# A change to a kernel

A Trainium2 kernel in Tile. Each change is traced through the code before it is run; then its result is given, and at the end why.

## The inputs

From the reference program:

~~~python
D_MODEL = 2048
BATCH = 1
SEQ = 256
DEPTH = 1
N_MEM = 256
RET_HEADS = 8
RET_QK_DIM = 128
RET_V_DIM = 256
D_RET_QK = RET_HEADS * RET_QK_DIM
D_RET_V = RET_HEADS * RET_V_DIM
RET_CHUNK = 128
RNN_WIDTH = D_MODEL
RNN_BLOCKS = 16
RNN_BLOCK = RNN_WIDTH // RNN_BLOCKS
RNN_CONV = 4
RG_C = 8.0
XA_HEADS = 4
XA_HEAD_DIM = D_MODEL // XA_HEADS
D_FF = 5632
FFN_CONV = 3
ROPE_BASE = 10000.0
NORM_EPS = 1e-6
GN_EPS = 1e-5
MAX_POS_OFFSET = 1024
kernel_name = "hybrid_retention_rglru_gated_merge"
~~~

The reference program's inputs, by name, type and shape:

~~~text
x: float32 [1, 256, 2048]
mem: float32 [1, 256, 2048]
positions: int32 [1, 256]
norm_mix_w: float32 [1, 2048]
w_in: float32 [1, 2048, 14336]
ret_gn_w: float32 [1, 2048]
rnn_conv_w: float32 [1, 4, 2048]
rnn_conv_b: float32 [1, 2048]
rg_w_a: float32 [1, 16, 128, 128]
rg_b_a: float32 [1, 2048]
rg_w_x: float32 [1, 16, 128, 128]
rg_b_x: float32 [1, 2048]
rg_lambda: float32 [1, 2048]
w_proj_ret: float32 [1, 2048, 2048]
w_proj_rnn: float32 [1, 2048, 2048]
w_mix_out: float32 [1, 2048, 2048]
norm_xa_w: float32 [1, 2048]
norm_mem_w: float32 [1, 2048]
xa_w_q: float32 [1, 2048, 2048]
xa_w_k: float32 [1, 2048, 2048]
xa_w_v: float32 [1, 2048, 2048]
xa_w_o: float32 [1, 2048, 2048]
norm_ffn_w: float32 [1, 2048]
ffn_w_up: float32 [1, 2048, 11264]
ffn_conv_w: float32 [1, 3, 11264]
ffn_conv_b: float32 [1, 11264]
ffn_w_down: float32 [1, 5632, 2048]
final_norm_w: float32 [2048]
~~~

## The kernel

This version passes the check below.

~~~python
from contextlib import ExitStack
import numpy as np
import concourse.bass as bass
import concourse.tile as tile
from concourse import mybir
from concourse._compat import with_exitstack
F32 = mybir.dt.float32
F32R = mybir.dt.float32r
I32 = mybir.dt.int32
AF = mybir.ActivationFunctionType
ALU = mybir.AluOpType
AX = mybir.AxisListType
P = 128
D = 2048
S = 256
NT = D // P
HEADS = 8
DK = 128
DV = 256
XH = 4
XD = D // XH
FF = 5632
NF = FF // P
BW = 512
KC = 4
KH = 2
RAW_BUFS = 3
PART_BUFS = 6
AHEAD = 2
WARM = 8
URGENT = 5
EPS = 1e-6
GN_EPS = 1e-5
FF_PARTS = [4, 4, 3]
O_Q, O_K, O_V, O_G = 0, 1024, 2048, 4096
O_XR, O_YR, O_GA, O_GB = 6144, 8192, 10240, 12288
C_ID, C_INVF, C_SIGN, C_DEC = 0, 128, 129, 130
C_WIDTH = 130 + HEADS * S
def constants():
    c = np.zeros((P, C_WIDTH), np.float32)
    c[:, C_ID : C_ID + P] = np.eye(P, dtype=np.float32)
    half = DK // 2
    inv = np.float32(10000.0) ** (
        -np.arange(half, dtype=np.float32) * np.float32(2.0) / np.float32(DK)
    )
    c[:, C_INVF] = np.concatenate([inv, inv])
    c[:, C_SIGN] = np.where(np.arange(P) < half, 1.0, -1.0)
    rel = np.arange(S, dtype=np.float64)[None, :] - np.arange(P, dtype=np.float64)[:, None]
    for h in range(HEADS):
        lg = np.log1p(-(2.0 ** (-5.0 - h)))
        dec = np.where(rel >= 0, np.exp(lg * np.maximum(rel, 0.0)), 0.0) * DK**-0.5
        c[:, C_DEC + h * S : C_DEC + (h + 1) * S] = dec
    return c
@with_exitstack
def hybrid_layer(
    ctx: ExitStack,
    tc: tile.TileContext,
    x: bass.AP,
    mem: bass.AP,
    positions: bass.AP,
    w_in: bass.AP,
    rg_w_a: bass.AP,
    rg_w_x: bass.AP,
    w_proj_ret: bass.AP,
    w_proj_rnn: bass.AP,
    w_mix_out: bass.AP,
    xa_w_q: bass.AP,
    xa_w_k: bass.AP,
    xa_w_v: bass.AP,
    xa_w_o: bass.AP,
    ffn_w_up: bass.AP,
    ffn_w_down: bass.AP,
    final_norm_w: bass.AP,
    consts: bass.AP,
    x_t: bass.AP,
    mem_t: bass.AP,
    by_feature: bass.AP,
    out: bass.AP,
):
    nc = tc.nc
    act, dve, pe, pool, sp = nc.scalar, nc.vector, nc.tensor, nc.gpsimd, nc.sync
    cp = ctx.enter_context(tc.tile_pool(name="cp", bufs=1))
    wp = ctx.enter_context(tc.tile_pool(name="wp", bufs=2))
    bp = ctx.enter_context(tc.tile_pool(name="bp", bufs=27))
    tp = ctx.enter_context(tc.tile_pool(name="tp", bufs=10))
    sp_ = ctx.enter_context(tc.tile_pool(name="sp", bufs=2))
    pm = ctx.enter_context(tc.tile_pool(name="pm", bufs=3, space=bass.MemoryType.PSUM))
    px = ctx.enter_context(tc.tile_pool(name="px", bufs=2, space=bass.MemoryType.PSUM))
    count = [0]
    def nm(s):
        count[0] += 1
        return f"{s}_{count[0]}"
    def big(shape, dt=F32, s="b"):
        return bp.tile(shape, dt, tag="big", name=nm(s))
    def tmp(s="t"):
        return tp.tile([P, 2, S], F32, tag="tmp", name=nm(s))
    def acc():
        return pm.tile([P, 2, BW], F32, tag="acc", name=nm("acc"))
    def small(shape=(P, 2, S)):
        return px.tile(list(shape), F32, tag="sm", name=nm("sm"))
    def load_rows(src, c, cs=slice(0, BW), t=None):
        if t is None:
            t = big([P, 2, BW], s="nat")
        rows = src[0].rearrange("(t p) d -> p t d", p=P)
        sp.dma_start(out=t[:, :, cs], in_=rows[:, :, c * BW + cs.start : c * BW + cs.stop])
        return t
    NF2 = 2 * NF
    pa = cp.tile([P, P], F32, name="pa")
    pb = cp.tile([P, 80], F32, name="pb")
    pf = cp.tile([P, 4, NF2], F32, name="pf")
    act.dma_start(out=pa, in_=by_feature[:, 0:P])
    cid = cp.tile([P, C_DEC], F32, name="cid")
    ident = cid[:, C_ID : C_ID + P]
    invf = cid[:, C_INVF : C_INVF + 1]
    sign = cid[:, C_SIGN : C_SIGN + 1]
    ones = cp.tile([P, P], F32, name="ones")
    dve.memset(ones, 1.0)
    mhalf = cp.tile([P, 8], F32, name="mhalf")
    dve.memset(mhalf, -0.5)
    early = sp_.tile([P, 1], F32, tag="pt3", bufs=2, name="early")
    act.activation(early, ones[:, 0:1], AF.Identity, scale=ones[:, 1:2])
    warm = px.tile([P, 2, S], F32, tag="sm", name="warm")
    for _ in range(WARM):
        pe.matmul(warm[:, 0, 0:P], ones, ones, start=True, stop=True)
    w0 = w_in[0]
    plan = []
    for g in range(2):
        for c in (O_Q, O_K):
            plan += [(w0, 0, NT, c + g * BW), (w0, 0, NT, O_V + g * 1024 + (c == O_K) * BW)]
        plan += [(w0, 0, NT, O_G + g * 1024 + b * BW) for b in range(2)]
    for b in range(4):
        plan += [(w0, 0, NT, c + b * BW) for c in (O_XR, O_YR)]
    for c, w in ((O_GB, w_proj_rnn[0]), (O_GA, w_proj_ret[0])):
        for b in range(4):
            plan += [(w0, 0, NT, c + b * BW), (w, 0, NT, b * BW)]
    plan += [(w_mix_out[0], 0, NT, b * BW) for b in range(4)]
    plan += [(w, 0, NT, b * BW) for b in range(4) for w in (xa_w_k[0], xa_w_q[0])]
    plan += [(w, 0, NT, b * BW) for w in (xa_w_v[0], xa_w_o[0]) for b in range(4)]
    b0 = 0
    for nb_ in FF_PARTS:
        for b in range(b0, b0 + nb_):
            plan += [(ffn_w_up[0], 0, NT, c + b * BW) for c in (0, FF)]
        plan += [(ffn_w_down[0], b0 * BW, 4 * nb_, b * BW) for b in range(4)]
        b0 += nb_
    stream = [(w, row + k * P, c) for w, row, nk, c in plan for k in range(0, nk, KC)]
    ahead, taken, gemms = [], [0], [0]
    xin = []
    def load_x(n):
        while len(xin) < n:
            t = big([P, 2, BW], s="nat")
            rows = x[0].rearrange("(t p) d -> p t d", p=P)
            c = len(xin) * BW
            act.dma_start(out=t, in_=rows[:, :, c : c + BW])
            xin.append(t)
    def prefetch(n):
        while len(ahead) < n and taken[0] < len(stream):
            w, row, c = stream[taken[0]]
            taken[0] += 1
            raw = wp.tile([P, KC, BW], F32, tag="raw", bufs=RAW_BUFS, name=nm("raw"))
            src = w[row : row + KC * P, c : c + BW].rearrange("(k p) n -> p k n", p=P)
            first = taken[0] == 1
            if taken[0] <= 4:
                xs.load(2 * taken[0] - 1)
            for a, b in ((0, 1), (1, 2), (2, 4)) if first else ((0, 2), (2, 4)) if taken[0] <= 3 else ((0, 4),):
                sp.dma_start(out=raw[:, a:b, :], in_=src[:, a:b, :])
                if a == 0 and taken[0] <= 4:
                    xs.load(2 * taken[0])
            if first:
                sp.dma_start(out=cid, in_=consts[:, 0:C_DEC])
                sp.dma_start(out=pb, in_=by_feature[:, P : P + 80])
                sp.dma_start(out=pf.rearrange("p a n -> p (a n)"), in_=by_feature[:, P + 80 :])
            parts = []
            for k in range(0, KC, KH):
                if taken[0] <= 4:
                    xs[2 * (taken[0] - 1) + k // KH]
                hi = wp.tile([P, KH, BW], F32R, tag="hi", bufs=PART_BUFS, name=nm("hi"))
                lo = wp.tile([P, KH, BW], F32R, tag="lo", bufs=PART_BUFS, name=nm("lo"))
                for cs in (slice(k, k + 1), slice(k + 1, k + 2)) if first and k == 0 else (slice(k, k + KH),):
                    ds = slice(cs.start - k, cs.stop - k)
                    if first and k == 0:
                        dve.tensor_copy(hi[:, ds], raw[:, cs, :])
                    else:
                        act.copy(hi[:, ds], raw[:, cs, :])
                    dve.tensor_tensor(
                        out=lo[:, ds], in0=raw[:, cs, :], in1=hi[:, ds].bitcast(F32), op=ALU.subtract
                    )
                parts.append((hi, lo))
            ahead.append(((row, c), parts))
            if taken[0] >= 4:
                load_x(min(4, 2 * (taken[0] - 3)))
    pending, step = [], [0]
    def later(n, fn):
        pending.append((step[0] + n + 1, fn))
    def chunks(nk, w, row, c):
        w_, row_, nk_, c_ = plan[gemms[0]]
        assert (row_, nk_, c_) == (row, nk, c) and w_.tensor is w.tensor, (gemms[0], row, nk, c)
        gemms[0] += 1
        for k in range(0, nk, KC):
            prefetch(1)
            (r_, c_), parts = ahead.pop(0)
            assert (r_, c_) == (row + k * P, c)
            prefetch(AHEAD)
            yield k, parts
            step[0] += 1
            due = [p for p in pending if p[0] <= step[0]]
            pending[:] = [p for p in pending if p[0] > step[0]]
            for _, fn in due:
                fn()
    def gemm_t(w, row, st, nk, col):
        accs = [acc(), acc()]
        first = gemms[0] == 0
        phase = 0
        for k0, parts in chunks(nk, w, row, col):
            last = k0 + KC >= nk
            for pr in range(2):
                if first and k0 == 0:
                    runs = [[(t, kk, j) for t in (0, 1)] for kk in range(KC) for j in range(2)]
                else:
                    if k0 == 0:
                        phase = 0
                    elif last:
                        phase = 1
                    runs = [[(t, kk, j) for j in range(2) for kk in range(KC)] for t in (phase, 1 - phase)]
                    phase = 1 - phase
                for t, kk, j in (r for run in runs for r in run):
                    k = k0 + kk
                    sx = st[k // 2][:, k % 2, :]
                    part = parts[kk // KH][t][:, kk % KH, (2 * pr + j) * P : (2 * pr + j + 1) * P]
                    a = accs[pr][:, j, :]
                    if t == 1:
                        a, sx = a[:, S:BW], sx[:, 0:S]
                    pe.matmul(
                        a, part, sx, start=k == 0 and t == 0, stop=k == nk - 1 and t == 0, skip_group_check=True
                    )
                if pr == 0 and not last:
                    st[(k0 + KC) // 2 + 1]
        return accs
    def products_n(o, sx, hi, lo, tt, start, stop):
        h = sx[:, tt * P : (tt + 1) * P]
        l = sx[:, S + tt * P : S + (tt + 1) * P]
        pe.matmul(o, h, hi, start=start, stop=False)
        pe.matmul(o, l, hi, start=False, stop=False)
        pe.matmul(o, h, lo, start=False, stop=stop)
    def gemm_n(w, row, st, nk, col):
        a = acc()
        for k0, parts in chunks(nk, w, row, col):
            for tt in range(2):
                for kk in range(KC):
                    k = k0 + kk
                    hi, lo = (t[:, kk % KH, :] for t in parts[kk // KH])
                    products_n(a[:, tt, :], st[k // 2][:, k % 2, :], hi, lo, tt, k == 0, k == nk - 1)
        return a
    def product(o, l, r, start, stop):
        for i, (a, b) in enumerate(((l[0], r[0]), (l[0], r[1]), (l[1], r[0]))):
            pe.matmul(o, a, b, start=start and i == 0, stop=stop and i == 2, skip_group_check=True)
    def halves(t, j, cs=slice(0, S)):
        return t[:, j, cs], t[:, j, S + cs.start : S + cs.stop]
    def transposed(rows):
        for k in range(0, rows.shape[2], 2 * P):
            t = small()
            for j in range(2):
                for tt in range(2):
                    pe.transpose(
                        t[:, j, tt * P : (tt + 1) * P], rows[:, tt, k + j * P : k + (j + 1) * P], ident
                    )
            yield t
    def joined(a, s="j"):
        c = tmp("c")
        o = tmp(s)
        with tc.high_priority(URGENT):
            act.copy(c, a[:, :, S:BW])
            dve.tensor_tensor(out=o, in0=a[:, :, 0:S], in1=c, op=ALU.add)
        return o
    def split_pair(src, scale=None):
        t = big([P, 2, BW], F32R, s="s")
        if scale is None:
            act.copy(t[:, :, 0:S], src)
            dve.tensor_tensor(out=t[:, :, S:BW], in0=src, in1=t[:, :, 0:S].bitcast(F32), op=ALU.subtract)
        else:
            act.mul(t[:, :, 0:S], src, scale)
            dve.scalar_tensor_tensor(
                out=t[:, :, S:BW], in0=src, scalar=scale, in1=t[:, :, 0:S].bitcast(F32),
                op0=ALU.mult, op1=ALU.subtract,
            )
        return t
    def split_rows(a, r):
        hi, lo = (big([P, 2, BW], F32R, s="v") for _ in range(2))
        for tt in range(2):
            c = r[:, tt : tt + 1]
            act.mul(hi[:, tt, :], a[:, tt, :], c)
            dve.scalar_tensor_tensor(
                out=lo[:, tt, :], in0=a[:, tt, :], scalar=c, in1=hi[:, tt, :].bitcast(F32),
                op0=ALU.mult, op1=ALU.subtract,
            )
        return hi, lo
    def split_cols(src, wcol):
        t = big([P, 2, BW], F32R, s="s")
        for j in range(2):
            act.activation(t[:, j, 0:S], src[:, j, :], AF.Identity, scale=wcol(j))
            dve.scalar_tensor_tensor(
                out=t[:, j, S:BW], in0=src[:, j, :], scalar=wcol(j), in1=t[:, j, 0:S].bitcast(F32),
                op0=ALU.mult, op1=ALU.subtract,
            )
        return t
    half_rs0 = cp.tile([P, 2], F32, name="half_rs0")
    def col(t, base):
        return lambda i: t[:, base + i : base + i + 1]
    p_mix, p_cb = col(pa, 0), col(pa, 80)
    def p_cw(i, t):
        return pa[:, 16 + i * 16 + t : 17 + i * 16 + t]
    p_xa, p_mem, p_ffn = (col(pb, b) for b in (32, 48, 64))
    def spread_tokens(r):
        diag = tmp("diag")
        bc = small((P, S))
        for tt in range(2):
            dve.tensor_scalar_mul(diag[:, 0, tt * P : (tt + 1) * P], ident, r[:, tt : tt + 1])
            pe.matmul(
                bc[:, tt * P : (tt + 1) * P], ones, diag[:, 0, tt * P : (tt + 1) * P], start=True, stop=True
            )
        act.copy(rsb, bc)
    def rsqrt_small(ap, n, scale, eps):
        v = sp_.tile([P, n], F32, tag="rv", bufs=4, name=nm("rv"))
        dve.tensor_scalar(out=v, in0=ap, scalar1=scale, scalar2=eps, op0=ALU.mult, op1=ALU.add)
        o = sp_.tile([P, n], F32, tag="ro", bufs=5, name=nm("ro"))
        pool.tensor_tensor(out=o, in0=v, in1=mhalf[:, 0:n], op=ALU.pow)
        return o
    class Pairs(list):
        def __init__(self, src, wcol):
            self.src, self.wcol, self.raw = src, wcol, []
        def load(self, n, eng=None):
            while len(self.raw) < n:
                k2 = len(self.raw)
                t = tmp("xt")
                (eng or sp).dma_start(out=t, in_=self.src[:, 2 * k2 : 2 * k2 + 2, :])
                self.raw.append(t)
        def __getitem__(self, i):
            while len(self) <= i:
                k2 = len(self)
                self.load(min(NT // 2, k2 + 3))
                self.append(split_cols(self.raw[k2], lambda j: self.wcol(2 * k2 + j)))
            return list.__getitem__(self, i)
    xs = Pairs(x_t, p_mix)
    qacc = gemm_t(w0, 0, xs, NT, O_Q)
    posi = big([P, S], I32, s="posi")
    sp.dma_start(out=posi, in_=positions[0].partition_broadcast(P))
    def rms(rows, pin=False):
        ss = sp_.tile([P, 2, 4], F32, tag="ss0", name=nm("ss"))
        for c in range(4):
            for tt in range(2):
                junk = tp.tile([P, BW], F32, tag="tmp", name=nm("junk"))
                i = act.activation(junk, rows[c][:, tt, :], AF.Square, accum_out=ss[:, tt, c : c + 1])
                if pin:
                    tc.keep_in_program_order(i)
        var = sp_.tile([P, 2], F32, tag="var", name=nm("var"))
        dve.tensor_reduce(out=var, in_=ss, axis=AX.X, op=ALU.add)
        return rsqrt_small(var, 2, 1.0 / D, EPS)
    rs0 = rms(xin, pin=True)
    dve.tensor_scalar_mul(half_rs0, rs0, 0.5)
    rsb = cp.tile([P, S], F32, name="rsb")
    spread_tokens(rs0)
    rsb2 = rsb[:, None, :].to_broadcast([P, 2, S])
    def scaled(a, s):
        z = joined(a, s)
        dve.tensor_tensor(out=z, in0=z, in1=rsb2, op=ALU.mult)
        return z
    half_gn = pb[:, 16:32]
    dve.tensor_scalar_mul(half_gn, half_gn, 0.5)
    TWO_PI = 2.0 * np.pi
    C1 = 6.28125
    C2 = float(np.float32(np.round((TWO_PI - C1) * 2.0**17) / 2.0**17))
    C3 = TWO_PI - C1 - C2
    MAGIC = 12582912.0
    cos = cp.tile([P, S], F32, name="cos")
    sin = cp.tile([P, S], F32, name="sin")
    ang, turns, red = (tmp("rot")[:, 0, :] for _ in range(3))
    dve.tensor_copy(ang, posi)
    dve.tensor_scalar_mul(ang, ang, invf)
    dve.tensor_scalar(out=turns, in0=ang, scalar1=1.0 / TWO_PI, scalar2=MAGIC, op0=ALU.mult, op1=ALU.add)
    dve.tensor_scalar_add(turns, turns, -MAGIC)
    dve.scalar_tensor_tensor(out=red, in0=turns, scalar=-C1, in1=ang, op0=ALU.mult, op1=ALU.add)
    dve.scalar_tensor_tensor(out=red, in0=turns, scalar=-C2, in1=red, op0=ALU.mult, op1=ALU.add)
    dve.scalar_tensor_tensor(out=red, in0=turns, scalar=-C3, in1=red, op0=ALU.mult, op1=ALU.add)
    dve.tensor_scalar(out=red, in0=red, scalar1=3.1415925, scalar2=-3.1415925, op0=ALU.min, op1=ALU.max)
    act.activation(sin, red, AF.Sin)
    dve.scalar_tensor_tensor(out=ang, in0=red, scalar=-1.0, in1=red, op0=ALU.mult, op1=ALU.max)
    dve.tensor_scalar(out=ang, in0=ang, scalar1=-1.0, scalar2=float(np.pi / 2), op0=ALU.mult, op1=ALU.add)
    act.activation(cos, ang, AF.Sin)
    dve.scalar_tensor_tensor(out=sin, in0=sin, scalar=sign, in1=rsb, op0=ALU.mult, op1=ALU.mult)
    dve.tensor_tensor(out=cos, in0=cos, in1=rsb, op=ALU.mult)
    def rotated(a):
        o = []
        cb = cos[:, None, :].to_broadcast([P, 2, S])
        for pr in range(2):
            q = joined(a[pr], "q")
            ta, tb = tmp("ta"), tmp("tb")
            dve.tensor_tensor(out=ta, in0=q, in1=cb, op=ALU.mult)
            for lo_, hi_ in ((0, 64), (64, 128)):
                dve.tensor_tensor(
                    out=tb[lo_:hi_], in0=q[64 - lo_ : 128 - lo_],
                    in1=sin[64 - lo_ : 128 - lo_, None, :].to_broadcast([64, 2, S]), op=ALU.mult,
                )
            dve.tensor_add(ta, ta, tb)
            o.append(split_pair(ta))
        return o
    ret = []
    def finish_head(g, hh, raw):
        for t in transposed(raw):
            ret.append(split_cols(t, lambda j: half_gn[:, g * 8 + hh * 2 + j : g * 8 + hh * 2 + j + 1]))
    def retain(g, qr, kr, vs, dec, gates):
        stats = sp_.tile([P, 8, 2], F32, tag="mv", name=nm("mv"))
        raws = []
        def scores(hh):
            sc = small((P, 384))
            k, q = kr[hh // 2], qr[hh // 2]
            product(sc[:, 0:S], halves(k, hh % 2, slice(0, P)), halves(q, hh % 2), True, True)
            late = slice(P, S)
            product(sc[:, S : S + P], halves(k, hh % 2, late), halves(q, hh % 2, late), True, True)
            pr_ = tp.tile([P, 384], F32, tag="pret", bufs=2, name=nm("pret"))
            dve.tensor_tensor(out=pr_[:, 0:S], in0=sc[:, 0:S], in1=dec[:, hh, :], op=ALU.mult)
            dve.tensor_tensor(out=pr_[:, S:384], in0=sc[:, S:384], in1=dec[:, hh, 0:P], op=ALU.mult)
            phi, plo = (tp.tile([P, 384], F32R, tag="tmp", name=nm("ps")) for _ in range(2))
            act.copy(phi, pr_)
            dve.tensor_tensor(out=plo, in0=pr_, in1=phi.bitcast(F32), op=ALU.subtract)
            later(0, lambda: values(hh, phi, plo))
        def values(hh, phi, plo):
            vc = slice((hh % 2) * DV, (hh % 2 + 1) * DV)
            v0, v1 = ([t[:, tt, vc] for t in vs[hh // 2]] for tt in range(2))
            p0, p1, p2 = ([t[:, c * P : (c + 1) * P] for t in (phi, plo)] for c in range(3))
            ro = small()
            product(ro[:, 0, :], p0, v0, True, True)
            product(ro[:, 1, :], p1, v0, True, False)
            product(ro[:, 1, :], p2, v1, False, True)
            bn = sp_.tile([P, 2, 6], F32, tag="bn", name=nm("bn"))
            rc = tmp("rc")
            act.copy(rc, ro)
            for tt in range(2):
                dve.bn_stats(out=bn[:, tt, :], in_=rc[:, tt, :])
                dve.bn_aggr(out=stats[:, 2 * hh + tt, :], in_=bn[:, tt, :])
            raws.append(rc)
            if hh == 3:
                normalise()
        def normalise():
            rstd = rsqrt_small(stats[:, :, 1], 8, 1.0, GN_EPS).rearrange("p (h t) -> p h t", t=2)
            for tt in range(2):
                dve.tensor_scalar_mul(rstd[:, :, tt], rstd[:, :, tt], rs0[:, tt : tt + 1])
            for hh in range(4):
                for tt in range(2):
                    y = raws[hh][:, tt, :]
                    dve.scalar_tensor_tensor(
                        out=y, in0=y, scalar=stats[:, 2 * hh + tt, 0:1],
                        in1=gates[hh // 2][:, tt, (hh % 2) * DV : (hh % 2 + 1) * DV],
                        op0=ALU.subtract, op1=ALU.mult,
                    )
                    act.mul(y, y, rstd[:, hh, tt : tt + 1])
                later(1 + hh // 2, lambda hh=hh: finish_head(g, hh, raws[hh]))
        for hh in range(4):
            later(hh, lambda hh=hh: scores(hh))
    for g in range(2):
        dec = big([P, 4, S], s="dec")
        vs, turned = [], []
        for b, o in enumerate((O_Q, O_K)):
            a = qacc if g == b == 0 else gemm_t(w0, 0, xs, NT, o + g * BW)
            if b == 0:
                sp.dma_start(
                    out=dec,
                    in_=consts[:, C_DEC + g * 4 * S : C_DEC + (g + 1) * 4 * S].rearrange("p (h s) -> p h s", s=S),
                )
            if g > 0:
                turned.append(rotated(a))
            v = gemm_n(w0, 0, xs, NT, O_V + g * 1024 + b * BW)
            if g == 0:
                turned.append(rotated(a))
            vs.append(split_rows(v, rs0))
        qr, kr = turned
        gates = []
        for b in range(2):
            a = gemm_n(w0, 0, xs, NT, O_G + g * 1024 + b * BW)
            t = big([P, 2, BW], s="gate")
            for tt in range(2):
                act.activation(t[:, tt, :], a[:, tt, :], AF.Tanh, scale=half_rs0[:, tt : tt + 1])
            dve.scalar_tensor_tensor(out=t, in0=t, scalar=1.0, in1=a, op0=ALU.add, op1=ALU.mult)
            gates.append(t)
        retain(g, qr, kr, vs, dec, gates)
    lam = pb[:, 0:16]
    def sm16(s):
        return cp.tile([P, 16], F32, name=s)
    lt = tmp("lt")
    l_abs, l_z, l_s, l_s2, l_p = (lt[:, 0, 16 * i : 16 * i + 16] for i in range(5))
    dve.scalar_tensor_tensor(out=l_abs, in0=lam, scalar=-1.0, in1=lam, op0=ALU.mult, op1=ALU.max)
    act.activation(l_z, l_abs, AF.Exp, scale=-1.0)
    dve.tensor_scalar_add(l_s, l_z, 2.0)
    dve.reciprocal(l_s, l_s)
    dve.tensor_mul(l_s, l_s, l_z)
    dve.tensor_mul(l_s2, l_s, l_s)
    dve.memset(l_p, 2.0 / 17.0)
    for i in range(7, -1, -1):
        dve.tensor_mul(l_p, l_p, l_s2)
        dve.tensor_scalar_add(l_p, l_p, 2.0 / (2 * i + 1))
    dve.tensor_mul(l_p, l_p, l_s)
    dve.tensor_scalar(out=l_z, in0=lam, scalar1=-1.0, scalar2=0.0, op0=ALU.mult, op1=ALU.max)
    dve.tensor_add(l_p, l_p, l_z)
    half_c, neg_half_c, half_ba, half_bx = (sm16(f"h{i}") for i in range(4))
    dve.tensor_scalar_mul(half_c, l_p, 4.0)
    dve.tensor_scalar_mul(neg_half_c, l_p, -4.0)
    dve.tensor_scalar_mul(half_ba, pa[:, 96:112], 0.5)
    dve.tensor_scalar_mul(half_bx, pa[:, 112:128], 0.5)
    K0 = float(np.sqrt(2.0 / np.pi))
    rnn = []
    def recur(b, rgw, xr, gl):
        aa, tt_, ti = big([P, 4, S], s="aa"), big([P, 4, S], s="tt"), big([P, 4, S], s="ti")
        for j in range(4):
            t = 4 * b + j
            c1 = slice(t, t + 1)
            gp = small()
            for i in range(2):
                pe.matmul(gp[:, i, :], rgw[:, i, j, :], xr[:, j, :], start=True, stop=True)
            tr = tp.tile([P, S], F32, tag="tr", bufs=2, name=nm("tr"))
            act.activation(tr, gp[:, 0, :], AF.Tanh, scale=0.5, bias=half_ba[:, c1])
            act.activation(ti[:, j, :], gp[:, 1, :], AF.Tanh, scale=0.5, bias=half_bx[:, c1])
            act.activation(aa[:, j, :], tr, AF.Exp, scale=neg_half_c[:, c1], bias=neg_half_c[:, c1])
            act.activation(tt_[:, j, :], tr, AF.Tanh, scale=half_c[:, c1], bias=half_c[:, c1])
        for pr in range(2):
            cs = slice(2 * pr, 2 * pr + 2)
            a2 = tmp("a2")
            dve.tensor_tensor(out=a2, in0=aa[:, cs, :], in1=aa[:, cs, :], op=ALU.mult)
            dve.scalar_tensor_tensor(
                out=tt_[:, cs, :], in0=a2, scalar=1.0, in1=tt_[:, cs, :], op0=ALU.add, op1=ALU.mult
            )
        act.activation(tt_, tt_, AF.Sqrt, scale=0.25)
        dve.scalar_tensor_tensor(out=ti, in0=ti, scalar=1.0, in1=xr, op0=ALU.add, op1=ALU.mult)
        dve.tensor_tensor(out=ti, in0=ti, in1=tt_, op=ALU.mult)
        for j in range(4):
            dve.tensor_tensor_scan(
                out=xr[:, j, :], data0=aa[:, j, :], data1=ti[:, j, :], initial=0.0, op0=ALU.mult, op1=ALU.add
            )
        for pr in range(2):
            o = tmp("rn")
            cs = slice(2 * pr, 2 * pr + 2)
            dve.tensor_tensor(out=o, in0=xr[:, cs, :], in1=gl[:, cs, :], op=ALU.mult)
            rnn.append(split_pair(o, 0.5))
    for b in range(4):
        rgw = big([P, 2, 4, P], s="rgw")
        for i, src in enumerate((rg_w_a, rg_w_x)):
            sp.dma_start(out=rgw[:, i], in_=src[0, 4 * b : 4 * b + 4].rearrange("g i j -> i g j"))
        xr = big([P, 4, S], s="xr")
        for pr, a in enumerate(gemm_t(w0, 0, xs, NT, O_XR + b * BW)):
            z = scaled(a, "xz")
            for j in range(2):
                t = 4 * b + 2 * pr + j
                y = xr[:, 2 * pr + j, :]
                act.activation(y, z[:, j, :], AF.Identity, scale=p_cw(3, t), bias=p_cb(t))
                for s in range(1, 4):
                    dve.scalar_tensor_tensor(
                        out=y[:, s:S], in0=z[:, j, 0 : S - s], scalar=p_cw(3 - s, t), in1=y[:, s:S],
                        op0=ALU.mult, op1=ALU.add,
                    )
        gl = big([P, 4, S], s="gl")
        for pr, a in enumerate(gemm_t(w0, 0, xs, NT, O_YR + b * BW)):
            y = scaled(a, "yz")
            y2, th = tmp("y2"), tmp("yt")
            act.activation(y2, y, AF.Square)
            dve.tensor_scalar(out=y2, in0=y2, scalar1=0.044715 * K0, scalar2=K0, op0=ALU.mult, op1=ALU.add)
            dve.tensor_tensor(out=y2, in0=y2, in1=y, op=ALU.mult)
            act.activation(th, y2, AF.Tanh)
            dve.scalar_tensor_tensor(
                out=gl[:, 2 * pr : 2 * pr + 2, :], in0=th, scalar=1.0, in1=y, op0=ALU.add, op1=ALU.mult
            )
        later(0, lambda a=(b, rgw, xr, gl): recur(*a))
    def gated(c0, w, st, b):
        sig = []
        for a in gemm_t(w0, 0, xs, NT, c0 + b * BW):
            z = scaled(a, "gz")
            t = tp.tile([P, 2, S], F32, tag="sig", bufs=4, name=nm("sig"))
            act.activation(t, z, AF.Tanh, scale=0.5)
            sig.append(t)
        res = []
        for pr, a in enumerate(gemm_t(w, 0, st, NT, b * BW)):
            z = joined(a, "pz")
            res.append((sig[pr], z))
        return res
    mb = []
    for b in range(4):
        o = big([P, 4, S], s="mb")
        for pr, (s_, z) in enumerate(gated(O_GB, w_proj_rnn[0], rnn, b)):
            dve.scalar_tensor_tensor(
                out=o[:, 2 * pr : 2 * pr + 2, :], in0=s_, scalar=1.0, in1=z, op0=ALU.add, op1=ALU.mult
            )
        mb.append(o)
    merged = []
    for b in range(4):
        for pr, (s_, z) in enumerate(gated(O_GA, w_proj_ret[0], ret, b)):
            m = tmp("m")
            dve.scalar_tensor_tensor(out=m, in0=s_, scalar=1.0, in1=z, op0=ALU.add, op1=ALU.mult)
            dve.tensor_add(m, m, mb[b][:, 2 * pr : 2 * pr + 2, :])
            merged.append(split_pair(m, 0.5))
    hrow = [load_rows(x, c) for c in range(4)]
    mnat = [load_rows(mem, c) for c in range(4)]
    ms = Pairs(mem_t, p_mem)
    def residual(w, st, out, wcol, steps=None):
        ss = sp_.tile([P, 2, 4], F32, tag="ss0", name=nm("ss"))
        for b in range(4):
            if steps:
                steps(b)
            h = hrow[b]
            dve.tensor_add(h, h, gemm_n(w, 0, st, NT, b * BW))
            squares(h, ss, b)
            for pr in range(2):
                later(pr, lambda b=b, pr=pr: turn(b, pr, out, wcol))
        return ss
    def turn(b, pr, out, wcol):
        for t in transposed(hrow[b][:, :, pr * S : (pr + 1) * S]):
            out.append(split_cols(t, lambda j: wcol(4 * b + 2 * pr + j)))
    def squares(y, ss, i):
        for tt in range(2):
            square(y[:, tt, :], ss[:, tt, i : i + 1])
    def square(y, o):
        junk = tp.tile([P, BW], F32, tag="tmp", name=nm("junk"))
        act.activation(junk[:, 0 : y.shape[1]], y, AF.Square, accum_out=o)
    def rstd_rows(ss):
        var = sp_.tile([P, 2], F32, tag="var", name=nm("var"))
        dve.tensor_reduce(out=var, in_=ss, axis=AX.X, op=ALU.add)
        return rsqrt_small(var, 2, 1.0 / D, EPS)
    rsms = []
    def memory_steps(b):
        if b == 1:
            rsms.append(rms(mnat))
            later(3, lambda: spread_tokens(rsms[0]))
        if b == 3:
            ms.load(2)
            later(0, lambda: ms[0])
            later(1, lambda: ms[1])
    h1s = []
    ss1 = residual(w_mix_out[0], merged, h1s, p_xa, memory_steps)
    lscale = sp_.tile([P, 2], F32, tag="ls", name="lscale")
    dve.tensor_scalar_mul(lscale, rstd_rows(ss1), float(XD**-0.5))
    pTs = []
    def softmax(q, k):
        lg = small()
        for tt in range(2):
            for i in range(4):
                product(
                    lg[:, tt, :], halves(q[i // 2], i % 2, slice(tt * P, (tt + 1) * P)),
                    halves(k[i // 2], i % 2), i == 0, i == 3,
                )
        mx, nb, sm, rsm = (sp_.tile([P, 2], F32, tag=f"sx{i}", name=nm("sx")) for i in range(4))
        dve.tensor_reduce(out=mx, in_=lg, axis=AX.X, op=ALU.max)
        dve.scalar_tensor_tensor(out=nb, in0=mx, scalar=-1.0, in1=lscale, op0=ALU.mult, op1=ALU.mult)
        pr_ = tmp("prob")
        for tt in range(2):
            c1 = slice(tt, tt + 1)
            act.activation(
                pr_[:, tt, :], lg[:, tt, :], AF.Exp, scale=lscale[:, c1], bias=nb[:, c1], accum_out=sm[:, c1]
            )
        dve.reciprocal(rsm, sm)
        for tt in range(2):
            dve.tensor_scalar_mul(pr_[:, tt, :], pr_[:, tt, :], rsm[:, tt : tt + 1])
        later(1, lambda: transpose_probs(pr_))
    def transpose_probs(pr_):
        t = small()
        for kt in range(2):
            for tt in range(2):
                pe.transpose(t[:, kt, tt * P : (tt + 1) * P], pr_[:, tt, kt * P : (kt + 1) * P], ident)
        pT = tp.tile([P, 2, S], F32, tag="sig", bufs=4, name=nm("pT"))
        act.copy(pT, t)
        pTs.append(pT)
    for b in range(XH):
        ks = []
        for a in gemm_t(xa_w_k[0], 0, ms, NT, b * BW):
            z = joined(a, "kz")
            dve.tensor_tensor(out=z, in0=z, in1=rsb2, op=ALU.mult)
            ks.append(split_pair(z))
        qs = [split_pair(joined(a, "qz")) for a in gemm_t(xa_w_q[0], 0, h1s, NT, b * BW)]
        later(0, lambda a=(qs, ks): softmax(*a))
    osp = []
    def attend(b, v):
        phi, plo = (tp.tile([P, 2, S], F32R, tag="tmp", name=nm("ps")) for _ in range(2))
        act.copy(phi, pTs[b])
        dve.tensor_tensor(out=plo, in0=pTs[b], in1=phi.bitcast(F32), op=ALU.subtract)
        for pr in range(2):
            o = small()
            for j in range(2):
                cs = slice((2 * pr + j) * P, (2 * pr + j + 1) * P)
                for kt in range(2):
                    product(
                        o[:, j, :], [t[:, kt, cs] for t in v], (phi[:, kt, :], plo[:, kt, :]), kt == 0, kt == 1
                    )
            oc = tmp("oc")
            act.copy(oc, o)
            osp.append(split_pair(oc))
    for b in range(XH):
        v = split_rows(gemm_n(xa_w_v[0], 0, ms, NT, b * BW), rsms[0])
        later(0, lambda b=b, v=v: attend(b, v))
    h2s = []
    ss2 = residual(xa_w_o[0], osp, h2s, p_ffn)
    rs2 = rstd_rows(ss2)
    later(1, lambda: spread_tokens(rs2))
    def conv_up(c0, b, dst):
        for pr, a in enumerate(gemm_t(ffn_w_up[0], 0, h2s, NT, c0 + b * BW)):
            z = scaled(a, "uz")
            for j in range(2):
                t = c0 // P + 4 * b + 2 * pr + j
                y = dst[:, 2 * pr + j, :]
                act.activation(y, z[:, j, :], AF.Identity, scale=pf[:, 2, t : t + 1], bias=pf[:, 3, t : t + 1])
                for s in range(1, 3):
                    dve.scalar_tensor_tensor(
                        out=y[:, s:S], in0=z[:, j, 0 : S - s], scalar=pf[:, 2 - s, t : t + 1], in1=y[:, s:S],
                        op0=ALU.mult, op1=ALU.add,
                    )
    def down(b0, hid, b, final):
        n = len(hid) * 2
        h = hrow[b]
        if not final or b < 3:
            a = gemm_n(ffn_w_down[0], b0 * BW, hid, n, b * BW)
            dve.tensor_add(h, h, a)
            if final:
                finish(b)
            return
        accs = [acc(), acc()]
        parts = [p for _, ps in chunks(n, ffn_w_down[0], b0 * BW, b * BW) for p in ps]
        for tt in range(2):
            for c in range(2):
                cs = slice(c * S, (c + 1) * S)
                for k in range(n):
                    hi, lo = (t[:, k % KH, cs] for t in parts[k // KH])
                    products_n(accs[c][:, tt, 0:S], hid[k // 2][:, k % 2, :], hi, lo, tt, k == 0, k == n - 1)
                dve.tensor_add(h[:, tt, cs], h[:, tt, cs], accs[c][:, tt, 0:S])
                square(h[:, tt, cs], ss3[:, tt, b + c : b + c + 1])
            part = sp_.tile([P, 1], F32, tag="pt3", bufs=2, name=nm("pt3"))
            dve.tensor_reduce(out=part, in_=ss3[:, tt, 0:4], axis=AX.X, op=ALU.add)
            dve.tensor_scalar(out=part, in0=part, scalar1=1.0 / D, scalar2=EPS, op0=ALU.mult, op1=ALU.add)
            r = rsqrt_small(ss3[:, tt, 4:5], 1, 1.0 / D, part)
            for c in (3, 0, 1, 2):
                y = hrow[c][:, tt, :]
                if c == 3:
                    dve.scalar_tensor_tensor(
                        out=y, in0=y, scalar=r, in1=wfin[1][:, 1, :], op0=ALU.mult, op1=ALU.mult
                    )
                elif c == 1:
                    dve.tensor_scalar_mul(y, y, r)
                else:
                    act.mul(y, y, r)
                sp.dma_start(out=out[0, tt * P : (tt + 1) * P, c * BW : (c + 1) * BW], in_=y)
    ss3 = sp_.tile([P, 2, 5], F32, tag="ss3", bufs=1, name="ss3")
    def finish(b):
        for tt in range(2):
            y = hrow[b][:, tt, :]
            square(y, ss3[:, tt, b : b + 1])
            dve.tensor_tensor(out=y, in0=y, in1=wfin[b // 2][:, b % 2, :], op=ALU.mult)
    b0 = 0
    for part, nb_ in enumerate(FF_PARTS):
        final = part == len(FF_PARTS) - 1
        hid = []
        for b in range(b0, b0 + nb_):
            gt, vl = big([P, 4, S], s="fg"), big([P, 4, S], s="fv")
            conv_up(0, b, gt)
            conv_up(FF, b, vl)
            for pr in range(2):
                cs = slice(2 * pr, 2 * pr + 2)
                th, o = tmp("ft"), tmp("fo")
                act.activation(th, gt[:, cs, :], AF.Tanh, scale=0.5)
                dve.scalar_tensor_tensor(out=o, in0=th, scalar=1.0, in1=gt[:, cs, :], op0=ALU.add, op1=ALU.mult)
                dve.tensor_tensor(out=o, in0=o, in1=vl[:, cs, :], op=ALU.mult)
                hid.append(split_pair(o, 0.5))
        if final:
            wfin = []
            for i in range(2):
                t = big([P, 2, BW], s="wf")
                sp.dma_start(
                    out=t.rearrange("p a n -> p (a n)"),
                    in_=final_norm_w[i * 1024 : (i + 1) * 1024].partition_broadcast(P),
                )
                wfin.append(t)
        for b in range(4):
            down(b0, hid, b, final)
        b0 += nb_
_INS = [
    "x", "mem", "positions", "w_in", "rg_w_a", "rg_w_x", "w_proj_ret", "w_proj_rnn", "w_mix_out",
    "xa_w_q", "xa_w_k", "xa_w_v", "xa_w_o", "ffn_w_up", "ffn_w_down", "final_norm_w",
]
_BY_FEATURE = [
    "norm_mix_w", "rnn_conv_w", "rnn_conv_b", "rg_b_a", "rg_b_x",
    "rg_lambda", "ret_gn_w", "norm_xa_w", "norm_mem_w", "norm_ffn_w", "ffn_conv_w", "ffn_conv_b",
]
def kernel(**inputs):
    import concourse.bacc as bacc
    from concourse.bass_utils import run_bass_kernel_spmd
    nc = bacc.Bacc("TRN2", target_bir_lowering=False, num_devices=1, dynamic_dma_scratch_size=1024)
    arrays, args = {}, []
    given = {name: np.ascontiguousarray(inputs[name]) for name in _INS}
    given["consts"] = constants()
    for name in ("x", "mem"):
        by_feature = given[name][0].T.reshape(NT, P, S)
        given[name + "_t"] = np.ascontiguousarray(by_feature.transpose(1, 0, 2))
    columns = [np.asarray(inputs[name]).reshape(-1, P).T for name in _BY_FEATURE]
    given["by_feature"] = np.ascontiguousarray(np.concatenate(columns, axis=1))
    for name, a in given.items():
        arrays[f"in_{name}"] = a
        args.append(
            nc.dram_tensor(f"in_{name}", a.shape, mybir.dt.from_np(a.dtype), kind="ExternalInput").ap()
        )
    args.append(nc.dram_tensor("out_0", (1, S, D), F32, kind="ExternalOutput").ap())
    with tile.TileContext(nc) as tc:
        hybrid_layer(tc, *args)
    res = run_bass_kernel_spmd(nc, [arrays], core_ids=[0])
    return res.results[0]["out_0"]
~~~

## The check

Each version is built for the chip and then run in the instruction-level simulator with its race detector on. The run must end, and the outputs must be finite and agree with the reference within bounds. A version can fail by a data race, a semaphore race, a deadlock, NaN or inf, wrong values, a read of memory that it has not written, or a refusal by the build. The simulator fills memory that was never written with NaN and refuses most reads of bytes that still belong to an earlier tile. Tile gives a tile its slot at its first write; tiles of one tag take their slots in the order in which the code first writes them, while other ready work may be reordered; a deadlock over slots is found when the kernel is built. The race detector takes semaphore waits and drains, with what follows from them, as order. Queue order serves between TensorE's matmuls and transposes, except in the row-tile case below; on another engine it does not order a compute instruction's write after an earlier compute instruction's read, whatever the distance. It also counts as data races, when nothing orders them, two engines on one PSUM bank and 32-partition quadrant, reads included; two matmuls from different row tiles of one tiling mode into one bank and quadrant; and two Pool instructions in which different Q7 cores both read or both write the same 16 partitions, the cores being counted from each operand's start partition. A wait on an engine's compute instruction covers its earlier compute instructions. Most reads of SBUF or PSUM bytes last written under another tensor's name are refused, padding included.

## Change 1, to the kernel above

~~~diff
--- before.py
+++ after.py
@@ -108,7 +108,7 @@
     pa = cp.tile([P, P], F32, name="pa")
     pb = cp.tile([P, 80], F32, name="pb")
     pf = cp.tile([P, 4, NF2], F32, name="pf")
-    act.dma_start(out=pa, in_=by_feature[:, 0:P])
+    act.dma_start(out=pa[:, 0:16], in_=by_feature[:, 0:16])
     cid = cp.tile([P, C_DEC], F32, name="cid")
     ident = cid[:, C_ID : C_ID + P]
     invf = cid[:, C_INVF : C_INVF + 1]
@@ -166,6 +166,7 @@
                 if a == 0 and taken[0] <= 4:
                     xs.load(2 * taken[0])
             if first:
+                sp.dma_start(out=pa[:, 16:P], in_=by_feature[:, 16:P])
                 sp.dma_start(out=cid, in_=consts[:, 0:C_DEC])
                 sp.dma_start(out=pb, in_=by_feature[:, P : P + 80])
                 sp.dma_start(out=pf.rearrange("p a n -> p (a n)"), in_=by_feature[:, P + 80 :])
@@ -212,17 +213,16 @@
         phase = 0
         for k0, parts in chunks(nk, w, row, col):
             last = k0 + KC >= nk
-            for pr in range(2):
-                if first and k0 == 0:
-                    runs = [[(t, kk, j) for t in (0, 1)] for kk in range(KC) for j in range(2)]
-                else:
-                    if k0 == 0:
-                        phase = 0
-                    elif last:
-                        phase = 1
-                    runs = [[(t, kk, j) for j in range(2) for kk in range(KC)] for t in (phase, 1 - phase)]
-                    phase = 1 - phase
-                for t, kk, j in (r for run in runs for r in run):
+            tiles = [(kk, j) for j in range(2) for kk in range(KC)]
+            if first and k0 == 0:
+                runs = [[(t, pr, kk, j) for t in (0, 1)] for pr in range(2) for kk in range(KC) for j in range(2)]
+            elif last:
+                runs = [[(t, pr, kk, j) for kk, j in tiles] for pr in range(2) for t in (1 - pr, pr)]
+            else:
+                runs = [[(t, pr, kk, j) for pr in range(2) for kk, j in tiles] for t in (phase, 1 - phase)]
+                phase = 1 - phase
+            for i, run in enumerate(runs):
+                for t, pr, kk, j in run:
                     k = k0 + kk
                     sx = st[k // 2][:, k % 2, :]
                     part = parts[kk // KH][t][:, kk % KH, (2 * pr + j) * P : (2 * pr + j + 1) * P]
@@ -232,7 +232,7 @@
                     pe.matmul(
                         a, part, sx, start=k == 0 and t == 0, stop=k == nk - 1 and t == 0, skip_group_check=True
                     )
-                if pr == 0 and not last:
+                if i + 1 == len(runs) // 2 and not last:
                     st[(k0 + KC) // 2 + 1]
         return accs
     def products_n(o, sx, hi, lo, tt, start, stop):
@@ -327,11 +327,16 @@
     class Pairs(list):
         def __init__(self, src, wcol):
             self.src, self.wcol, self.raw = src, wcol, []
-        def load(self, n, eng=None):
+        def load(self, n):
             while len(self.raw) < n:
                 k2 = len(self.raw)
                 t = tmp("xt")
-                (eng or sp).dma_start(out=t, in_=self.src[:, 2 * k2 : 2 * k2 + 2, :])
+                src = self.src[:, 2 * k2 : 2 * k2 + 2, :]
+                if k2 == 0 and self is xs:
+                    sp.dma_start(out=t[:, 0, :], in_=src[:, 0, :])
+                    act.dma_start(out=t[:, 1, :], in_=src[:, 1, :])
+                else:
+                    sp.dma_start(out=t, in_=src)
                 self.raw.append(t)
         def __getitem__(self, i):
             while len(self) <= i:
@@ -357,7 +362,6 @@
     rs0 = rms(xin, pin=True)
     dve.tensor_scalar_mul(half_rs0, rs0, 0.5)
     rsb = cp.tile([P, S], F32, name="rsb")
-    spread_tokens(rs0)
     rsb2 = rsb[:, None, :].to_broadcast([P, 2, S])
     def scaled(a, s):
         z = joined(a, s)
@@ -365,28 +369,31 @@
         return z
     half_gn = pb[:, 16:32]
     dve.tensor_scalar_mul(half_gn, half_gn, 0.5)
+    cos = cp.tile([P, S], F32, name="cos")
+    sin = cp.tile([P, S], F32, name="sin")
     TWO_PI = 2.0 * np.pi
     C1 = 6.28125
     C2 = float(np.float32(np.round((TWO_PI - C1) * 2.0**17) / 2.0**17))
     C3 = TWO_PI - C1 - C2
     MAGIC = 12582912.0
-    cos = cp.tile([P, S], F32, name="cos")
-    sin = cp.tile([P, S], F32, name="sin")
-    ang, turns, red = (tmp("rot")[:, 0, :] for _ in range(3))
-    dve.tensor_copy(ang, posi)
-    dve.tensor_scalar_mul(ang, ang, invf)
-    dve.tensor_scalar(out=turns, in0=ang, scalar1=1.0 / TWO_PI, scalar2=MAGIC, op0=ALU.mult, op1=ALU.add)
-    dve.tensor_scalar_add(turns, turns, -MAGIC)
-    dve.scalar_tensor_tensor(out=red, in0=turns, scalar=-C1, in1=ang, op0=ALU.mult, op1=ALU.add)
-    dve.scalar_tensor_tensor(out=red, in0=turns, scalar=-C2, in1=red, op0=ALU.mult, op1=ALU.add)
-    dve.scalar_tensor_tensor(out=red, in0=turns, scalar=-C3, in1=red, op0=ALU.mult, op1=ALU.add)
-    dve.tensor_scalar(out=red, in0=red, scalar1=3.1415925, scalar2=-3.1415925, op0=ALU.min, op1=ALU.max)
-    act.activation(sin, red, AF.Sin)
-    dve.scalar_tensor_tensor(out=ang, in0=red, scalar=-1.0, in1=red, op0=ALU.mult, op1=ALU.max)
-    dve.tensor_scalar(out=ang, in0=ang, scalar1=-1.0, scalar2=float(np.pi / 2), op0=ALU.mult, op1=ALU.add)
-    act.activation(cos, ang, AF.Sin)
-    dve.scalar_tensor_tensor(out=sin, in0=sin, scalar=sign, in1=rsb, op0=ALU.mult, op1=ALU.mult)
-    dve.tensor_tensor(out=cos, in0=cos, in1=rsb, op=ALU.mult)
+    def tables():
+        spread_tokens(rs0)
+        ang, turns, red = (tmp("rot")[:, 0, :] for _ in range(3))
+        dve.tensor_copy(ang, posi)
+        dve.tensor_scalar_mul(ang, ang, invf)
+        dve.tensor_scalar(out=turns, in0=ang, scalar1=1.0 / TWO_PI, scalar2=MAGIC, op0=ALU.mult, op1=ALU.add)
+        dve.tensor_scalar_add(turns, turns, -MAGIC)
+        dve.scalar_tensor_tensor(out=red, in0=turns, scalar=-C1, in1=ang, op0=ALU.mult, op1=ALU.add)
+        dve.scalar_tensor_tensor(out=red, in0=turns, scalar=-C2, in1=red, op0=ALU.mult, op1=ALU.add)
+        dve.scalar_tensor_tensor(out=red, in0=turns, scalar=-C3, in1=red, op0=ALU.mult, op1=ALU.add)
+        dve.tensor_scalar(out=red, in0=red, scalar1=3.1415925, scalar2=-3.1415925, op0=ALU.min, op1=ALU.max)
+        act.activation(sin, red, AF.Sin)
+        dve.scalar_tensor_tensor(out=ang, in0=red, scalar=-1.0, in1=red, op0=ALU.mult, op1=ALU.max)
+        dve.tensor_scalar(out=ang, in0=ang, scalar1=-1.0, scalar2=float(np.pi / 2), op0=ALU.mult, op1=ALU.add)
+        act.activation(cos, ang, AF.Sin)
+        dve.scalar_tensor_tensor(out=sin, in0=sin, scalar=sign, in1=rsb, op0=ALU.mult, op1=ALU.mult)
+        dve.tensor_tensor(out=cos, in0=cos, in1=rsb, op=ALU.mult)
+    later(1, tables)
     def rotated(a):
         o = []
         cb = cos[:, None, :].to_broadcast([P, 2, S])
@@ -566,33 +573,24 @@
                 out=gl[:, 2 * pr : 2 * pr + 2, :], in0=th, scalar=1.0, in1=y, op0=ALU.add, op1=ALU.mult
             )
         later(0, lambda a=(b, rgw, xr, gl): recur(*a))
-    def gated(c0, w, st, b):
-        sig = []
-        for a in gemm_t(w0, 0, xs, NT, c0 + b * BW):
-            z = scaled(a, "gz")
-            t = tp.tile([P, 2, S], F32, tag="sig", bufs=4, name=nm("sig"))
-            act.activation(t, z, AF.Tanh, scale=0.5)
-            sig.append(t)
-        res = []
-        for pr, a in enumerate(gemm_t(w, 0, st, NT, b * BW)):
-            z = joined(a, "pz")
-            res.append((sig[pr], z))
-        return res
-    mb = []
+    def gated(c0, w, st, b, o):
+        a = gemm_n(w0, 0, xs, NT, c0 + b * BW)
+        t = tp.tile([P, 2, BW], F32, tag="sig", bufs=2, name=nm("sig"))
+        for tt in range(2):
+            act.activation(t[:, tt, :], a[:, tt, :], AF.Tanh, scale=half_rs0[:, tt : tt + 1])
+        z = gemm_n(w, 0, st, NT, b * BW)
+        dve.scalar_tensor_tensor(out=o, in0=t, scalar=1.0, in1=z, op0=ALU.add, op1=ALU.mult)
+        return o
+    merged = []
+    def turn_merged(m, pr):
+        for t in transposed(m[:, :, pr * S : (pr + 1) * S]):
+            merged.append(split_pair(t, 0.5))
+    mb = [gated(O_GB, w_proj_rnn[0], rnn, b, big([P, 2, BW], s="mb")) for b in range(4)]
     for b in range(4):
-        o = big([P, 4, S], s="mb")
-        for pr, (s_, z) in enumerate(gated(O_GB, w_proj_rnn[0], rnn, b)):
-            dve.scalar_tensor_tensor(
-                out=o[:, 2 * pr : 2 * pr + 2, :], in0=s_, scalar=1.0, in1=z, op0=ALU.add, op1=ALU.mult
-            )
-        mb.append(o)
-    merged = []
-    for b in range(4):
-        for pr, (s_, z) in enumerate(gated(O_GA, w_proj_ret[0], ret, b)):
-            m = tmp("m")
-            dve.scalar_tensor_tensor(out=m, in0=s_, scalar=1.0, in1=z, op0=ALU.add, op1=ALU.mult)
-            dve.tensor_add(m, m, mb[b][:, 2 * pr : 2 * pr + 2, :])
-            merged.append(split_pair(m, 0.5))
+        m = gated(O_GA, w_proj_ret[0], ret, b, big([P, 2, BW], s="m"))
+        dve.tensor_add(m, m, mb[b])
+        for pr in range(2):
+            later(pr, lambda m=m, pr=pr: turn_merged(m, pr))
     hrow = [load_rows(x, c) for c in range(4)]
     mnat = [load_rows(mem, c) for c in range(4)]
     ms = Pairs(mem_t, p_mem)
@@ -633,7 +631,7 @@
     ss1 = residual(w_mix_out[0], merged, h1s, p_xa, memory_steps)
     lscale = sp_.tile([P, 2], F32, tag="ls", name="lscale")
     dve.tensor_scalar_mul(lscale, rstd_rows(ss1), float(XD**-0.5))
-    pTs = []
+    pTs, done = [], [0]
     def softmax(q, k):
         lg = small()
         for tt in range(2):
@@ -660,9 +658,12 @@
         for kt in range(2):
             for tt in range(2):
                 pe.transpose(t[:, kt, tt * P : (tt + 1) * P], pr_[:, tt, kt * P : (kt + 1) * P], ident)
-        pT = tp.tile([P, 2, S], F32, tag="sig", bufs=4, name=nm("pT"))
+        if done[0] == len(pTs):
+            two = tp.tile([P, 2, BW], F32, tag="sig", bufs=2, name=nm("pT"))
+            pTs.extend(two[:, i, :].rearrange("p (k s) -> p k s", s=S) for i in range(2))
+        pT = pTs[done[0]]
+        done[0] += 1
         act.copy(pT, t)
-        pTs.append(pT)
     for b in range(XH):
         ks = []
         for a in gemm_t(xa_w_k[0], 0, ms, NT, b * BW):
@@ -723,8 +724,13 @@
                 for k in range(n):
                     hi, lo = (t[:, k % KH, cs] for t in parts[k // KH])
                     products_n(accs[c][:, tt, 0:S], hid[k // 2][:, k % 2, :], hi, lo, tt, k == 0, k == n - 1)
-                dve.tensor_add(h[:, tt, cs], h[:, tt, cs], accs[c][:, tt, 0:S])
-                square(h[:, tt, cs], ss3[:, tt, b + c : b + c + 1])
+                y = h[:, tt, cs]
+                dve.tensor_add(y, y, accs[c][:, tt, 0:S])
+                junk = tp.tile([P, S], F32, tag="tr", bufs=2, name=nm("junk"))
+                dve.scalar_tensor_tensor(
+                    out=junk, in0=y, scalar=1.0, in1=y, op0=ALU.mult, op1=ALU.mult,
+                    accum_out=ss3[:, tt, b + c : b + c + 1],
+                )
             part = sp_.tile([P, 1], F32, tag="pt3", bufs=2, name=nm("pt3"))
             dve.tensor_reduce(out=part, in_=ss3[:, tt, 0:4], axis=AX.X, op=ALU.add)
             dve.tensor_scalar(out=part, in0=part, scalar1=1.0 / D, scalar2=EPS, op0=ALU.mult, op1=ALU.add)
@@ -739,7 +745,8 @@
                     dve.tensor_scalar_mul(y, y, r)
                 else:
                     act.mul(y, y, r)
-                sp.dma_start(out=out[0, tt * P : (tt + 1) * P, c * BW : (c + 1) * BW], in_=y)
+                queue = act if c == 2 else sp
+                queue.dma_start(out=out[0, tt * P : (tt + 1) * P, c * BW : (c + 1) * BW], in_=y)
     ss3 = sp_.tile([P, 2, 5], F32, tag="ss3", bufs=1, name="ss3")
     def finish(b):
         for tt in range(2):
~~~

### Trace

1. Hunks in order.
 - `pa` load split: columns 0:16 stay on the act queue, columns 16:128 go to sp inside the `first` branch of `prefetch`.
 - `gemm_t`: loops over `pr` and `t` regrouped; PSUM tag `acc`, start/stop flags, place of the `st[...]` touch.
 - `Pairs.load`: `eng` dropped; the first x tile comes as two DMAs.
 - `spread_tokens(rs0)` and the rope tables move into `tables`, deferred by `later(1, tables)`; touches `rsb`, `cos`, `sin`, tag `tmp`, tag `sm`.
 - `gated` becomes token-major with `gemm_n`; `sig` becomes 2 slots of [P,2,BW]; `merged` is filled by `turn_merged`; `m` uses tag `big`.
 - `pTs`: two heads share a `sig` tile.
 - `down`: the square moves to DVE with `accum_out`, junk in tag `tr`.
 - Output DMA for c == 2 moves to act.

2. `pa`. Is any column read before its writer? `p_mix = col(pa, 0)` is read with indices 0..15, inside the act-loaded part. Columns 16.. are read by `p_cw` (16..79), `p_cb` (80..95), `half_ba` and `half_bx` (96..127). All of those are traced after `qacc = gemm_t(...)`, whose first `prefetch` issues `pa[:, 16:P]`. The pieces tile 0..128 exactly, and Tile puts the waits on the DMAs.

3. First x tile. `t[:, 0, :]` and `t[:, 1, :]` cover both halves of the tile, each [P, S]. `split_cols` reads both, so it waits on both DMAs. `self is xs` is evaluated only when `load` runs, after `xs` is bound. Remaining calls are `xs.load(n)`, `self.load(...)` and `ms.load(2)`; none passes `eng`.

4. `gemm_t`, first trip of the first GEMM. `runs` has 2*4*2 = 16 entries, pr outermost; each does t=0 then t=1 for one (pr, kk, j). At k=0, t=0 the start matmul writes all 512 columns of bank j of accs[pr], then t=1 adds into columns 256:512. The `st` touch is at i = 7, after pr 0, and it calls st[3], as before.
 In later GEMMs k0=0 has phase 0: t=0 for pr 0,1, then t=1. `tiles` is j outer, kk inner, so each of the four banks gets its k=0 start before anything accumulates there, and no other start touches that bank. k0=4 has (1,0), k0=8 has (0,1), touching st[7] after run 0.
 Every `gemm_t` call has nk 16, so the last trip is never also the first.

5. Last trip, k0=12: pr 0 runs t = 1, 0; pr 1 runs t = 0, 1. Formerly both pr ended on t=0, because `elif last: phase = 1` ran for each pr. Does pr 1 now accumulate after its stop? Yes: stop is at k=15, t=0, and eight t=1 matmuls follow with start and stop false. The Trainium skill on PSUM states that `last_mm` behaves as 0x0 and that the bits stay set until the next `first_mm` there, so they add. `skip_group_check=True` is on the call. Readers (`joined`) are traced after the whole loop and depend on these matmuls too. The sums hold the same terms.

6. `tables`. qacc takes four chunks, so step is 4 and the due step is 6: after the second chunk of the V GEMM (g=0, b=0). `rotated(a)` for g=0 runs after that GEMM's four chunks, so `cos`, `sin` and `rsb` are written before it in trace order. The first `scaled` is later still. `posi`, in `big`, is held slightly longer: 8 xs + 4 xin + posi + dec = 14 of 27 slots, so no shortage. The rot and diag tiles follow the rms junk tiles in `tmp`, whose writes are already traced. Resolved.

7. `gated` values. Old: tanh(0.5·z·rs) per token along the free axis. New: rows are tokens, scale `half_rs0[:, tt]`, the same factor. Then (tanh+1)·z into `o`; in0 is SBUF `t`, in1 is PSUM `z`: one PSUM tensor input. Plan order (w0, then w, per b) matches. Three `acc` slots serve a and z.

8. `merged` order. `later(pr)` after b fires after chunks 0 and 1 of the following GEMM; each call yields one transposed tile and one entry. Thus merged[2b], merged[2b+1] in order. For b=3, entries 6 and 7 arrive after chunks 0 and 1 of the first mix GEMM, and they are read at k0=12. The GEMM's own list index is evaluated only then. `rnn` entries 6 and 7 come from `recur` after the first chunk of gated b=0's gate GEMM, before `w_proj_rnn` begins. `split_pair(t, 0.5)` reads PSUM on act, then DVE; DVE needs act's output, so the two reads of that bank are ordered.

9. Slots of `big`. Through O_GB: xs 8, ret 8, rnn 8 = 24, plus mb 0..2 = 27. Does mb[3] deadlock? Its slot is taken at its first write, the DVE op after the final `w_proj_rnn` matmul; rnn's readers need no further `big` slot, so rnn frees first. In O_GA: 8+8+4 = 20 with one m and merged pairs growing while mb shrinks, at most about 24. After m3, hrow 4, mnat 4 and merged 8 stay below 27, xs and ret having been released.

10. `sig`: 4 × 2 KiB becomes 2 × 4 KiB, unchanged total. `done` runs 0,1,2,3: new tiles at 0 and 2, so exactly two pT tiles, both slots. The last transpose (softmax after chunk 0, transpose two steps later) falls inside V GEMM b=0; `attend(0)` fires after chunk 0 of b=1. All halves are written before being read.

11. `down`. For tt, c: y is SBUF [P,256], junk [P,256] in `tr` is 1 KiB, the tag's size. `accum_out` goes to ss3 columns 3 and 4; `part` sums columns 0:4, and column 4 enters `rsqrt_small`. Is it a sum? The Trainium skill's Vector pages describe accumulator outputs, but not how this instruction reduces; the printed lines do not settle it either. Both inputs are the same SBUF rows, so quadrants agree. If it sums, the value equals the old `square`.

12. Output. act.mul writes c == 2, and act's DMA reads it under Tile's wait; DRAM column ranges are disjoint.

13. Nothing followed reaches a failure. The riskiest new access is pr 1's accumulation after stop, closed by the written-bits rule; the remaining doubt is the `accum_out` reduction and, less, the tight 27-slot point. A pass is forecast.

Verdict before the run: it passes the check (chance of passing: 83 in 100).

### Result

The version passed the check. It also gave the right result on a Trainium2 chip.

## Why change 1 passed

A near version read memory that it had not written, or went out of bounds:

~~~text
RuntimeError: Attempt to read data for psum tensor acc_106_588 (id: 7) accessed memory that's potentially conflicting with
  - acc_2_98 (line 98, id: 3)
~~~

From that version to this one:

~~~diff
--- before.py
+++ after.py
@@ -217,7 +217,6 @@
             if first and k0 == 0:
                 runs = [[(t, pr, kk, j) for t in (0, 1)] for pr in range(2) for kk in range(KC) for j in range(2)]
-            elif k0 == 0 or last:
-                runs = [[(t, pr, kk, j) for kk, j in tiles] for pr in range(2) for t in (pr, 1 - pr)]
-                phase = 0
+            elif last:
+                runs = [[(t, pr, kk, j) for kk, j in tiles] for pr in range(2) for t in (1 - pr, pr)]
             else:
                 runs = [[(t, pr, kk, j) for pr in range(2) for kk, j in tiles] for t in (phase, 1 - phase)]
~~~

The weak place is the order of the first trip in `gemm_t`. Only a `t == 0` matmul at `k == 0` carries `start`, and it spans all 512 columns of its bank; `t == 1` adds into `a[:, S:BW]`. So each bank must meet `t == 0` first.

Here `elif last` never holds at `k0 == 0`, since `nk` is 16. After the first GEMM's own branch, that trip reaches `for t in (phase, 1 - phase)` with `phase = 0`: both `pr` do `t = 0`, then `t = 1`. The `(1 - pr, pr)` order comes only when every bank is already started.

The near version's `elif k0 == 0 or last:` with `(pr, 1 - pr)` ran `pr = 1` as `t = 1, 0`. Its first matmul into `accs[1]` then accumulated onto bytes this tile had never written. The message fits: `acc_2_98` is the second tile of the first GEMM, whose branch is safe. With three `acc` slots, V taking the third, `acc_106_588` is likely `accs[1]` of the O_K GEMM, in that slot.

The PSUM page gives the rule: without `first_mm` a matmul adds where the bit is set, and a later `first_mm` overwrites. On a chip the near order would therefore lose those `t = 1` products (not run).

The trace in hindsight. Step 4 decided it: it found `phase` 0 on the first trip of later GEMMs and the `k == 0` start of each of the four banks ahead of any accumulation. Step 13 ranked the accumulation after `stop` as riskiest; that was already closed in step 5, and the near version broke on the start order instead. The result settles step 11's doubt: `accum_out` gives the wanted sum, in the simulator and on the chip. It also settles step 9's tight point, 24 + 3 = 27 slots before `mb[3]`.

To carry over. When the matmuls of an accumulation are reordered, list for each PSUM bank the first matmul of the first trip, and check that it is the one with `start`.
